# A change to a kernel

A Trainium2 kernel in raw Bass. Each change is traced through the code before it is run; then its result is given, and at the end why.

## The inputs

From the reference program:

~~~python
D_MODEL = 1024
BATCH = 1
SEQ = 512
DEPTH = 2
MIX_WIDTH = D_MODEL
MLA_HEADS = 8
MLA_NOPE_DIM = 64
MLA_ROPE_DIM = 32
MLA_V_DIM = 64
MLA_Q_LORA = 384
MLA_KV_LORA = 256
MLA_WIDTH = MLA_HEADS * MLA_V_DIM
ROPE_THETA = 10000.0
Q_BLOCK = 128
CONV_CH = MIX_WIDTH - MLA_WIDTH
CONV_GROUPS = 8
CONV_K = 31
IN_COLS = MLA_Q_LORA + MLA_KV_LORA + MLA_ROPE_DIM + 2 * CONV_CH
D_FF = 2816
FFN_CONV_K = 3
EPS = 1e-6
DEPTH_2 = 1
HEAD_DIM = 64
N_HEADS = D_MODEL // HEAD_DIM
NSA_HEADS = N_HEADS // 2
SWA_HEADS = N_HEADS - NSA_HEADS
NSA_KV = 2
NSA_GROUP = NSA_HEADS // NSA_KV
SWA_KV = 2
SWA_GROUP = SWA_HEADS // SWA_KV
MIX_WIDTH_2 = (NSA_HEADS + SWA_HEADS) * HEAD_DIM
SWA_WINDOW = 128
NSA_WINDOW = 512
CMP_LEN = 32
CMP_STRIDE = 16
CMP_HIDDEN = 256
SLC_BLOCK = 64
SLC_TOPK = 16
NSA_BRANCHES = 3
BAND_QBLOCK = 128
SLC_QCHUNK = 64
CONV_WIDTH = 3
RMS_EPS = 1e-6
NEG = -1e30
BIG = 1e9
IN_WIDTH = int(sum(IN_SIZES))
IN_SPLITS = [int(v) for v in np.cumsum(IN_SIZES)[:-1]]
def setup_inputs(seed=0):
    out = dict(first_inputs(seed))
    for name, value in second_inputs(seed + 1).items():
        if name != "x":
            out[name + "_2"] = value
    return out
def setup_inputs(seed=0):
    import zlib
    import numpy as np
    out = dict(_drawn_inputs(seed))
    spreads = {}
    factors = {'g_mix': 5.745,
     'g_q': 8.0,
     'g_kv': 8.0,
     'g_conv_ln': 4.236,
     'b_conv_ln': 3.011,
     'g_ffn': 3.615,
     'b_dw_ffn': 2.997,
     'swa_sinks_2': 5.153,
     'conv_b_2': 3.495,
     'b_dw_conv': 3.233}
    for name, (base, spread) in spreads.items():
        noise = np.random.default_rng([zlib.crc32(name.encode()), seed]).standard_normal(out[name].shape)
        drawn = base * np.exp(spread * noise) if base else spread * noise
        out[name] = __import__('jax').numpy.asarray(drawn.astype(out[name].dtype))
    for name, factor in factors.items():
        out[name] = (out[name] * factor).astype(out[name].dtype)
    return out
~~~

## The kernel

This version passes the check below. Parts that the changes do not touch are left out, as marked.

~~~python
import concourse.bass as bass
from concourse import mybir
from contextlib import ExitStack, contextmanager
import numpy as np
P = 128
D, SEQ, DEPTH = 1024, 512, 2
KD = D // P
NT = SEQ // P
EPS = 1e-6
H, NOPE, ROPE, VD = 8, 64, 32, 64
HQ = NOPE + ROPE
QL, KVL = 384, 256
# ... lines 13 to 20 left out
RAW = 4
# ... lines 22 to 30 left out
SLABS = S_DN + 4 * KD
GROUPS = SLABS // RAW
assert SLABS % RAW == 0 and sum(DN_K) == KF
# ... lines 34 to 62 left out
H2, HD2, KV2 = 8, 64, 2
# ... lines 64 to 68 left out
ROPED = [("kc", 0, 512), ("ks", 0, 768), ("kw", 0, 1024), ("kx", 0, 1816)] + \
    [("qn", j, j * HD2) for j in range(4)] + [("qx", j, 1304 + j * HD2) for j in range(4)]
# ... lines 71 to 73 left out
VG, VG_K = 384 + NG, 2
JS = CL // 2
NV, NCMP = KD // VG_K, 2 * JS // 4
# ... lines 77 to 79 left out
AT2 = {slab: n for n, slab in enumerate(SEQ2)}
T_BANK = (0, 1, 0, 1, 0, 1, 2, 3, 0, 1, 0, 2, 7)
S2_O = len(SEQ2)
assert sorted(SEQ2) == sorted([("t", i) for i in range(len(T_ORDER))] + [("v", i) for i in range(NV)] + [("c", i) for i in range(NCMP)])
# ... lines 84 to 86 left out
    same = [m for m in range(n) if (SEQ2[m][0] == "c") == (SEQ2[n][0] == "c") and (SEQ2[n][0] == "c" or ring2(m) == ring2(n))]
# ... lines 88 to 93 left out
G2 = DEPTH * GROUPS
SC_CMP, SC_SLC, SC_WIN, SC_SWA = range(4)
PAIRS = H2 // 2
# ... lines 97 to 122 left out
NCP = 32
K_EYE, K_CMP, K_DIAG, K_PREV, K_ROWV, K_INVF, K_TURN, K_SIGN, K_COS, K_SIN = (
    0, 128, 256, 384, 512, 637, 638, 639, 640, 1152)
assert K_DIAG == K_CMP + NT * NCP
# ... lines 127 to 129 left out
        self.sem, self.before, self.per = sem, before, per
# ... lines 131 to 134 left out
        self.eng, self.sem, self.base, self.n, self.total = eng, sem, 0, 0, 0
# ... lines 136 to 142 left out
        outer, before = self.base + self.n, self.total
# ... lines 144 to 148 left out
def build(nc, A, out):
# ... lines 150 to 152 left out
    with ctx:
# ... lines 154 to 161 left out
        raw = sb("raw", [P, RAW, SLAB])
# ... lines 163 to 194 left out
        def at(name, shape, off, dt=f32):
# ... lines 196 to 198 left out
        KB = 1024
# ... lines 200 to 234 left out
        ct_all = at("ct_all", [P, NT, PAIRS, P], 38 * KB)
# ... lines 236 to 243 left out
        cs = at("cs", [P, 2, NT * PAIRS, NCP], 28 * KB)
        mixp = at("mixp", [P, KD, SEQ], 0)
        mix = at("mix", [P, KD, SEQ], 68 * KB)
        hid = at("hid", [P, 4, 2 * NCP], 84 * KB)
        kcT = at("kcT", [P, 2 * NCP], 85 * KB)
        vcn = at("vcn", [P, KV2 * HD2], 85 * KB + 512)
        w2k = at("w2k", [P, 2, 2 * HD2], 86 * KB)
        w2v = at("w2v", [P, 2, HD2], 87 * KB)
# ... lines 252 to 262 left out
        raw_ready = [sem(f"raw_ready{i}") for i in range(RAW)]
        def tally(name, before=0, per=0):
            return Tally(sem(name), before, per)
        hi_ready = tally("hi_ready", 0, SLABS)
        lo_ready = tally("lo_ready", RAW, SLABS)
        slab_used = tally("slab_used", 0, SLABS)
# ... lines 269 to 279 left out
        ssq_done = tally("ssq_done", 1, Q_DN)
        sum_hi, sum_lo = tally("sum_hi", 0, 7), tally("sum_lo", 0, 7)
        stat_done = tally("stat_done", 0, 6)
# ... lines 283 to 342 left out
        flat_done = tally("flat_done")
# ... lines 344 to 384 left out
        def slot(n0, k, n):
            return raw[:, n0 % RAW, 0:k * n].rearrange("p (k n) -> p k n", k=k)
# ... lines 387 to 394 left out
        def split_aps(g, n0):
# ... lines 396 to 398 left out
            half = ROPE // 2
            if n0 == S_UQ - 1:
# ... lines 401 to 404 left out
                return [(dst(0, ROPE), src(0, ROPE)), (dst(ROPE, ROPE + half), src(half, ROPE)),
                        (dst(ROPE + half, 2 * ROPE), src(0, half))]
# ... lines 407 to 414 left out
        def _(sp):
            def load(g, n0, dst, src):
                if n0 not in JOINED or isinstance(g, int):
                    sp.wait_ge(lo_ready.sem, g * RAW + (n0 + (n0 + 1 in JOINED and not isinstance(g, int)) - RAW + 1 + lo_ready.before))
                sp.dma_start(dst, src).then_inc(raw_ready[n0 % RAW], 16)
# ... lines 420 to 461 left out
            for p, (kind, i) in enumerate(SEQ2):
                if p == 6:
                    sp.wait_ge(x_done.sem, x_done.at(DEPTH, 0))
                    for dst, t in ((w2k[:, :, 0:HD2], 0), (w2k[:, :, HD2:], 0), (w2v[:, :, :], 1)):
                        sp.dma_start(dst, A["cmp_w2_2"][0, t].rearrange("(m p) n -> p m n", p=P)).then_inc(w2_ready, 16)
                if kind == "t":
# ... lines 468 to 471 left out
                    load(G2, p, slot(p, KD, P)[:, :, 0:HD2], d_in2[:, :, c:c + HD2])
                    sp.dma_start(slot(p, KD, P)[:, :, HD2:P], d_in2[:, :, c + PAIRS * HD2:c + (PAIRS + 1) * HD2])\
# ... lines 474 to 484 left out
            for n, (k0, j) in enumerate([(PAIRS, j) for j in range(4)] + [(0, m // 2) for m in O_ORDER[::2]]):
                to = slot(S2_O + n, PAIRS, 2 * P)
                of = A["w_out_2"][0].rearrange("(z e c p) n -> z e p c n", z=2, e=2, c=PAIRS)[k0 // PAIRS]
                load(G2, S2_O + n, to[0:HD2, :, :], of[0, :, :, j * 2 * P:(j + 1) * 2 * P])
                sp.dma_start(to[HD2:P, :, :], of[1, :, :, j * 2 * P:(j + 1) * 2 * P]).then_inc(o2_ready[n], 16)
# ... lines 490 to 499 left out
        def _(pe):
            mm = nc.tensor.matmul
            def mm3(o, w, m, start, stop):
                (wh, wl), (mh, ml) = w, m
                mm(o, wh, mh, start=start, stop=False)
                mm(o, wh, ml, start=False, stop=False)
                return mm(o, wl, mh, start=False, stop=stop)
            def slab_ready(g, n0):
                pe.wait_ge(lo_ready.sem, g * RAW + (n0 + 1 + lo_ready.before))
            def sum_parts(L, n, of, slot, to=None, start=True, stop=True):
                pe.wait_ge(sum_lo.sem, sum_lo.at(L, n + 1))
                to = STAT if to is None else to
                mm(to[:, :], ones_r[:, :], of[:, slot, 0, :], start=start, stop=False)
                last = mm(to[:, :], ones_r[:, :], of[:, slot, 1, :], start=False, stop=stop)
                if stop:
                    last.then_inc(stat_done.sem, 1)
            def sums(L, n_ready, n_free):
# ... lines 517 to 519 left out
                mm(STAT[:, :], ones[:, :], ssq[:, :], start=True, stop=False)
                pe.wait_ge(ssq_done.sem, ssq_done.at(L, n_ready))
                mm(STAT[:, :], ones[:, :], sq[:, :], start=False, stop=True).then_inc(stat_done.sem, 1)
# ... lines 523 to 540 left out
            def up_slab(g, L, i, s, s0, order, k0, between=None):
# ... lines 542 to 551 left out
                last.then_inc(slab_used.sem, 1)
# ... lines 553 to 555 left out
            def down(g, L, i, s0, xn, behind=None):
                for s in range(8):
# ... lines 558 to 567 left out
                    last.then_inc(slab_used.sem, 1)
                    if behind:
                        behind(s)
            with pe.Fori(0, DEPTH) as L:
                g = L * GROUPS
                for i, (kind, j) in enumerate(IN_ORDER):
# ... lines 574 to 594 left out
                    last.then_inc(slab_used.sem, 1)
                pe.wait_ge(c_copy.sem, c_copy.at(L, KQ + KKV))
                for j in range(H // 2):
# ... lines 598 to 610 left out
                    last.then_inc(slab_used.sem, 1)
# ... lines 612 to 614 left out
                for i in range(H // 2):
# ... lines 616 to 622 left out
                    last.then_inc(kp_done.sem if i < H // 2 - 1 else slab_used.sem, 1)
                def scores(u):
# ... lines 625 to 635 left out
                    for e in range(2):
                        mm(S_B[u % 2][e][:, :], qT[:, 2 * c + e, t * P:(t + 1) * P], kT[:, 2 * c + e, :],
# ... lines 638 to 642 left out
                for t in range(NT):
                    tok = slice(t * P, (t + 1) * P)
# ... lines 645 to 648 left out
                    for k in range(KKV):
                        last = mm3(bank[V_B[t]][:, :], (c_hi[:, KQ + k, tok], c_lo[:, KQ + k, tok]),
                                   [z[:, k, :] for z in w], k == 0, k == KKV - 1)
                    last.then_inc(vp_done.sem if t < NT - 1 else slab_used.sem, 1)
# ... lines 653 to 665 left out
                def values(u):
# ... lines 667 to 670 left out
                    for k in range(NT):
                        for e in range(2):
                            h = 2 * c + e
                            last = mm(O_B[c % 2][e * VD:(e + 1) * VD, t * P:(t + 1) * P], vN[:, k, h * VD:(h + 1) * VD],
# ... lines 675 to 701 left out
                wo(1, 0, KC - 1, KC).then_inc(slab_used.sem, 1)
                for m in range(2, KD - 2):
# ... lines 704 to 706 left out
                    if m % 2 == 1:
                        last.then_inc(slab_used.sem, 1)
# ... lines 709 to 713 left out
                wo(KD - 1, 0, 0, KC).then_inc(slab_used.sem, 1)
                for i, m in enumerate(O_ORDER):
# ... lines 716 to 721 left out
                    last.then_inc(o_even.sem if i % 2 == 0 else slab_used.sem, 1)
# ... lines 723 to 735 left out
            def turned_slab(p, i, between=None):
# ... lines 737 to 755 left out
                last.then_inc(slab_used.sem, 1)
            def value_slab(p, i):
                w = parts2(p, VG_K, VG)
                for t in range(NT):
                    tok = slice(t * P, (t + 1) * P)
                    for kk in range(VG_K):
                        k = i * VG_K + kk
                        last = mm3(VG_B[t][:, 0:VG], (h_hi[:, k, tok], h_lo[:, k, tok]),
                                   (w[0][:, kk, :], w[1][:, kk, :]), k == 0, k == KD - 1)
                last.then_inc(slab_used.sem, 1)
            def hidden_slab(p, i):
# ... lines 767 to 775 left out
                last.then_inc(slab_used.sem, 1)
            def root_columns():
                pe.wait_ge(rr_done.sem, 1)
                for t in range(NT):
                    last = mm(bank[6][:, t:t + 1], zr[0:1, 0, t * P:(t + 1) * P], ones[0:1, 0:1], start=True, stop=True)
                last.then_inc(rcol_mm.sem, 1)
            def cmp_turn(t):
                pe.wait_ge(hidc_done.sem, t + 1)
                for m in range(2):
                    last = nc.tensor.transpose(bank[6 + t][:, m * 2 * NCP:(m + 1) * 2 * NCP], hidc[0:2 * NCP, t, m * P:(m + 1) * P],
                                               const[0:2 * NCP, K_EYE:K_EYE + 2 * NCP])
                last.then_inc(hid_t.sem, 1)
            def cmp_keys():
                pe.wait_ge(w2_ready, 48)
                pe.wait_ge(hid_done.sem, 2)
                for m in range(2):
                    last = mm(bank[4][:, 0:2 * NCP], w2k[:, m, :], hid[:, m, :], start=m == 0, stop=m == 1)
                last.then_inc(kv_mm.sem, 1)
            def cmp_values():
                pe.wait_ge(hid_done.sem, 4)
                pe.wait_ge(sw_done.sem, 9)
                for m in range(2):
                    last = mm(bank[1][0:2 * NCP, 0:HD2], hid[:, 2 + m, :], w2v[:, m, :], start=m == 0, stop=m == 1)
                last.then_inc(kv_mm.sem, 1)
            def half(h):
                return slice(h % 2 * HD2, (h % 2 + 1) * HD2)
            def cmp_scores():
                pe.wait_ge(kv_done.sem, 2)
                pe.wait_ge(rope_done.sem, 8)
                for t in range(NT):
                    for c in range(PAIRS):
                        o = (t % 2 * PAIRS + c) * 2 * NCP
                        last = mm(C_B[t // 2][:, o:o + 2 * NCP], qn[:, c, t * P:(t + 1) * P], kcT[:, :], start=True, stop=True)
                    if t % 2 == 1:
                        last.then_inc(cs_mm.sem, 1)
            def cmp_turned(t):
                pe.wait_ge(coef_done.sem, t // 2 + 1)
                if t >= 2:
                    pe.wait_ge(ct_done.sem, t - 1)
                for c in range(PAIRS):
                    h = (t % 2 * PAIRS + c) * 2
                    last = nc.tensor.transpose(CT_B[t % 2][0:2 * NCP, c * P:(c + 1) * P],
                                               cs[:, t // 2, h:h + 2, :].rearrange("p h n -> p (h n)"), eye)
                last.then_inc(ct_mm.sem, 1)
            def turn_between(k):
                if 3 <= k < 3 + NT:
                    cmp_turned(k - 3)
            for p, (kind, i) in enumerate(SEQ2):
                slab_ready(G2, p)
                if kind == "t":
                    turned_slab(p, i, turn_between if i == len(T_ORDER) - 1 else None)
                elif kind == "v":
                    value_slab(p, i)
                else:
                    hidden_slab(p, i)
                if (kind, i) == ("t", 3):
                    root_columns()
                if (kind, i) == ("t", 6):
                    cmp_turn(0)
                if (kind, i) == ("t", 7):
                    cmp_keys()
                if (kind, i) == ("c", 7):
                    cmp_scores()
                    cmp_turn(1)
                if (kind, i) == ("t", 10):
                    cmp_values()
            pe.wait_ge(sinks_ready, 16)
            def scores2(u):
                b, c, t = UNITS[u]
                q, k = {SC_SLC: (qn, "ks"), SC_WIN: (qn, "kw"), SC_SWA: (qx, "kx")}[b]
                k0, n = keys_of(b, t)
                if u >= 2:
                    pe.wait_ge(e_done.sem, e_done.at(N, 2 * (u - 1)))
                if u == 0:
                    pe.wait_ge(kv_done.sem, 4)
                    pe.wait_ge(sw_done.sem, 10)
                if u == 1:
                    pe.wait_ge(sw_done.sem, 11)
                if b == SC_SWA and t == 0:
                    pe.wait_ge(rope_done.sem, len(ROPED) - PAIRS + 1 + c)
                o = S2_B[u % 2]
                c0 = first_col(b, t)
                for e in range(2):
                    mm(o[e][:, c0:c0 + n * P], q[half(e), c, t * P:(t + 1) * P],
                       k2[k][half(e), k0 * P:(k0 + n) * P], start=True, stop=False)
                for e in range(2):
                    if n == 2 and b == SC_SWA:
                        last = mm(o[e][:, 0:2 * P], eye_b[:, :], band_b[:, :], start=False, stop=True)
                    else:
                        last = mm(o[e][:, c0 + (n - 1) * P:c0 + n * P], eye_b[:, :], band_b[:, P:2 * P], start=False, stop=True)
                    if sink_new(u):
                        last = mm(o[e][:, 2 * P:2 * P + 1], eye, sinks[:, c + PAIRS * e:c + PAIRS * e + 1], start=True, stop=True)
                    last.then_inc(s_done.sem, 1)
            def turn2(u):
                b, c, t = UNITS[u]
                n = keys_of(b, t)[1]
                pe.wait_ge(r_done.sem, r_done.at(N, 2 * (u + 1)))
                for j in range(0, n, 2):
                    hv = HALVES[u] + j // 2
                    if hv >= 2:
                        pe.wait_ge(pt_done.sem, pt_done.at(N, hv - 1))
                    for k in range(j, min(j + 2, n)):
                        for e in range(2):
                            last = nc.tensor.transpose(bank[4 + hv % 2][:, (k % 2 * 2 + e) * P:(k % 2 * 2 + e + 1) * P],
                                                       pr2[:, u % 3, e, k * P:(k + 1) * P], eye)
                    last.then_inc(t_done.sem, 1)
            def values2(u):
                b, c, t = UNITS[u]
                k0, n = keys_of(b, t)
                v0 = {SC_SLC: 0, SC_WIN: 1, SC_SWA: 2}[b] * P
                o = bank[O_BANK[chunk_of(u)]]
# ... lines 887 to 892 stand in the diff
                    for n_ahead in banked_ahead(u):
                        pe.wait_ge(y_done.sem, y_done.at(N, n_ahead))
                    if chunk_of(u) == (SC_WIN, 3):
                        pe.wait_ge(rstd_done.sem, rstd_done.at(N, 3))
                pe.wait_ge(pt_done.sem, pt_done.at(N, HALVES[u + 1]))
                for k in range(n):
                    for e in range(2):
# ... lines 900 to 906 stand in the diff
                    scores2(s)
                if 2 <= s < len(UNITS) + 2:
                    turn2(s - 2)
                if s >= 3:
                    values2(s - 3)
                if s == U_MID + 5:
                    sums(N, PAIRS + 1, 2)
            def out_part(m, z, k0, k1):
                w = parts(S2_O + 4 * z + (m // 2 if z == 0 else O_ORDER.index(m) // 2), PAIRS, 2 * P)
                for k in range(k0, k1):
                    kk = k if z else PAIRS + k
                    last = mm3(bank[m][:, :], [p[:, k, m % 2 * P:(m % 2 + 1) * P] for p in w],
                               (h_hi[:, kk, :], h_lo[:, kk, :]), z == 0 and k == 0, z == 1 and k == PAIRS - 1)
                return last
            pe.wait_ge(op_lo.sem, op_lo.at(N, PAIRS))
            for m in range(KD):
                if m % 2 == 0:
                    slab_ready(G2, S2_O + m // 2)
                if m == 6:
                    pe.wait_ge(y_done.sem, y_done.at(N, 7))
                if m == 7:
                    pe.wait_ge(rstd_done.sem, rstd_done.at(N, 4))
                if m == 3:
                    out_part(m, 0, 0, 2)
                    pe.wait_ge(y_done.sem, y_done.at(N, 8))
                    pe.wait_ge(rstd_done.sem, rstd_done.at(N, 3))
                    sum_parts(N, SUM_NSA, s_nsa, 0)
                last = out_part(m, 0, 2 if m == 3 else 0, PAIRS)
                if m % 2 == 1:
                    last.then_inc(slab_used.sem, 1)
            for i, m in enumerate(O_ORDER):
                if i % 2 == 0:
                    slab_ready(G2, S2_O + 4 + i // 2)
                for k in range(PAIRS):
                    if i == 0:
                        pe.wait_ge(op_lo.sem, op_lo.at(N, PAIRS + k + 1))
                    last = out_part(m, 1, k, k + 1)
                last.then_inc(o2_even.sem if i % 2 == 0 else slab_used.sem, 1)
            n_mix = 2 * (PAIRS + 1) + KD - 1
            pe.wait_ge(ssq_done.sem, ssq_done.at(N, n_mix - 1))
            pe.wait_ge(rstd_done.sem, rstd_done.at(N, 4))
            mm(STAT[:, :], ones[:, :], ssq[:, :], start=True, stop=False)
            pe.wait_ge(ssq_done.sem, ssq_done.at(N, n_mix))
            mm(STAT[:, :], ones[:, :], sq[:, :], start=False, stop=False)
            for c in range(2):
                pe.wait_ge(mixsq_done.sem, c + 1)
                last = mm(STAT[:, :], ones[:, :], xsq[:, c, :], start=False, stop=c == 1)
            last.then_inc(stat_done.sem, 1)
            pe.wait_ge(rstd_done.sem, rstd_done.at(N, 5))
            w = [parts(S2_UP + s, KD, P) for s in range(2)]
            for s in range(2):
                slab_ready(G2, S2_UP + s)
                pe.wait_ge(z_done.sem, z_done.at(N, s - 3))
            def up_chunk(s, k):
                last = mm3(bank[s][:, :], (w[s][0][:, k, :], w[s][1][:, k, :]), (h_hi[:, k, :], h_lo[:, k, :]),
                           k == 0, k == KD - 1)
                if k == KD - 1:
                    last.then_inc(slab_used.sem, 1)
            for k in range(KD):
                pe.wait_ge(xsq_done.sem, k + 1)
                last = mm(STAT[:, :], ones[:, :], xsq[:, k % 4, :], start=k == 0, stop=k == KD - 1)
                last.then_inc(xsq_used.sem if k < KD - 1 else stat_done.sem, 1)
                pe.wait_ge(op_lo.sem, op_lo.at(N, KD + k + 1))
                up_chunk(0, k)
                if k >= 4:
                    up_chunk(1, k - 4)
            for k in range(KD - 4, KD):
                up_chunk(1, k)
            for s in range(2, 4):
                up_slab(G2, N, 0, s, S2_UP, range(KD), None)
            with pe.Fori(1, KF // 2) as i:
                up(i + G2, N, i, S2_UP, range(KD))
            with pe.Fori(0, KD // 2 - 1) as i:
                down(i * 2 + G2, N, i, S2_DN, 2 * KD)
            def turn_x(n):
                t, b = divmod(n, 2)
                if n >= 4:
                    pe.wait_ge(xt_done.sem, n - 3)
                for c in range(4):
                    last = nc.tensor.transpose(bank[n % 4][:, c * P:(c + 1) * P], x[:, 4 * b + c, t * P:(t + 1) * P], eye)
                last.then_inc(xt_t.sem, 1)
            pe.wait_ge(x_done.sem, x_done.at(N, 2 * KD))
            pe.wait_ge(zr_done.sem, zr_done.at(N, 2 * KF))
            down(G2 + KD - 2, N, KD // 2 - 1, S2_DN, 2 * KD, lambda s: turn_x(s))
            pe.wait_ge(xt_done.sem, 2 * NT)
            def turn_mix(t, c):
                return nc.tensor.transpose(bank[OUT_B[t][c // 4]][:, c % 4 * P:(c % 4 + 1) * P], mixg[:, c, t * P:(t + 1) * P], eye)
            pe.wait_ge(mixg_done.sem, KD - 1)
# ... lines 995 to 1004 left out
            for t in range(NT):
                tok = slice(t * P, (t + 1) * P)
                mm(STAT[:, t:t + 1], ssq[:, tok], ones[:, 0:1], start=True, stop=False)
                last = mm(STAT[:, t:t + 1], tz[:, 3, tok], ones[:, 0:1], start=False, stop=True)
# ... lines 1009 to 1019 left out
        def _(act):
# ... lines 1021 to 1025 left out
            def split(L, g, n0):
                act.wait_ge(raw_ready[n0 % RAW], (g + (n0 // RAW + 1)) * 16)
                if isinstance(g, int) and g == G2 and SPL <= n0 < S2_O:
# ... lines 1029 to 1033 left out
                    act.wait_ge(slab_used.sem, G2 * RAW + before2(n0) + 1)
                    A_(halves2(n0)[0], raw[:, n0 % RAW, :], ACT.Copy).then_inc(hi_ready.sem, 1)
# ... lines 1036 to 1040 left out
                if n0 >= SPL:
                    act.wait_ge(slab_used.sem, g * RAW + (n0 - SPL + 1))
# ... lines 1043 to 1104 left out
            with link.loop(DEPTH, 5) as L:
                g = L * GROUPS
                for i, (kind, j) in enumerate(IN_ORDER):
# ... lines 1108 to 1117 left out
                    if kind == "c":
                        act.wait_ge(slab_used.sem, g * RAW + (S_IN + i + 1))
# ... lines 1120 to 1153 left out
                for j in range(H // 2):
# ... lines 1155 to 1159 left out
                    act.wait_ge(slab_used.sem, g * RAW + (S_UQ + j + 1))
# ... lines 1161 to 1163 left out
                for i in range(H // 2):
                    if i < H // 2 - 1:
                        act.wait_ge(kp_done.sem, kp_done.at(L, i + 1))
                    else:
                        act.wait_ge(slab_used.sem, g * RAW + (S_UKV + 1))
# ... lines 1169 to 1202 left out
                for t in range(NT):
# ... lines 1204 to 1207 left out
                    else:
                        act.wait_ge(slab_used.sem, g * RAW + (S_UKV + 2))
# ... lines 1210 to 1285 left out
            def step2(n0):
                split(N, G2, n0 + SPL)
                act.wait_ge(slab_used.sem, G2 * RAW + n0 + 1)
            def copied(i):
# ... lines 1290 to 1292 left out
                sc = HD2 ** -0.5 if kind[0] == "q" else 1.0
# ... lines 1294 to 1313 left out
            def hidden_out(t):
                A_(hidc[0:2 * NCP, t, :], bank[6 + t][0:2 * NCP, 0:CHID], ACT.Gelu_apprx_tanh).then_inc(hidc_done.sem, 1)
            def turned_out(t):
                act.wait_ge(hid_t.sem, t + 1)
                for m in range(2):
                    A_(hid[:, 2 * t + m, :], bank[6 + t][:, m * 2 * NCP:(m + 1) * 2 * NCP], ACT.Copy).then_inc(hid_done.sem, 1)
            for p, (kind, i) in enumerate(SEQ2):
# ... lines 1321 to 1333 left out
                if (kind, i) == ("t", 11):
                    act.wait_ge(kv_mm.sem, 2)
                    for e in range(2):
                        A_(vcn[e * NCP:(e + 1) * NCP, e * HD2:(e + 1) * HD2], bank[1][e * NCP:(e + 1) * NCP, 0:HD2],
# ... lines 1338 to 1343 left out
                act.wait_ge(slab_used.sem, G2 * RAW + p + 1)
# ... lines 1345 to 1363 left out
                if (kind, i) == ("t", 7):
                    act.wait_ge(kv_mm.sem, 1)
                    act.wait_ge(flat_done.sem, 2)
                    for e in range(2):
                        A_(kcT[e * HD2:(e + 1) * HD2, e * NCP:(e + 1) * NCP], bank[4][e * HD2:(e + 1) * HD2, e * NCP:(e + 1) * NCP],
# ... lines 1369 to 1371 left out
                if (kind, i) == ("t", 11):
                    for t in range(NT):
                        act.wait_ge(ct_mm.sem, t + 1)
                        A_(ct_all[0:2 * NCP, t, :, :], CT_B[t % 2][0:2 * NCP, :].rearrange("p (c n) -> p c n", c=PAIRS),
                           ACT.Copy).then_inc(ct_done.sem, 1)
            for s in range(len(UNITS) + 2):
# ... lines 1378 to 1404 left out
                if s == U_MID + 6:
                    inv_root(N, 3, 0, H2 * HD2)
# ... lines 1407 to 1412 left out
            inv_root(N, 4, 1, H2 * HD2)
# ... lines 1414 to 1419 left out
            for i, m in enumerate(O_ORDER):
                if i % 2 == 0:
                    act.wait_ge(o2_even.sem, i // 2 + 1)
                else:
                    if i < KD - 1:
                        split(N, G2, S2_O + 4 + i // 2 + SPL)
                    act.wait_ge(slab_used.sem, G2 * RAW + S2_O + 4 + i // 2 + 1)
# ... lines 1427 to 1455 left out
        def _(dve):
# ... lines 1457 to 1460 left out
            def split(g, n0):
                dve.wait_ge(hi_ready.sem, g * RAW + (n0 + 1))
                if isinstance(g, int) and g == G2 and SPL <= n0 < S2_O:
                    hi, lo = halves2(n0)
                    v.tensor_tensor(lo, raw[:, n0 % RAW, :], hi.bitcast(f32), ALU.subtract).then_inc(lo_ready.sem, 1)
# ... lines 1466 to 1485 left out
            for n in range(RAW):
# ... lines 1487 to 1537 left out
            def up(g, L, i, s0, shifts, tap, n_root, ahead=False):
                for j in range(2):
                    for s in (2 * j, 2 * j + 1):
                        if ahead and s == 0:
                            split(g, s0 + s + SPL)
                        dve.wait_ge(slab_used.sem, g * RAW + (s0 + s + 1))
# ... lines 1544 to 1564 left out
            def down2(g, i, splits):
                for s in range(8):
                    if s < splits:
                        split(g, S2_DN + s + SPL)
                    if s % 4 == 3:
                        m = s // 4
                        dve.wait_ge(slab_used.sem, g * RAW + (S2_DN + s + 1))
# ... lines 1572 to 1577 left out
            with link.loop(DEPTH, 2 + KC + 2 * KF) as L:
# ... lines 1579 to 1596 left out
                for i, (kind, j) in enumerate(IN_ORDER):
# ... lines 1598 to 1600 left out
                    if kind == "g":
                        dve.wait_ge(slab_used.sem, g * RAW + (S_IN + i + 1))
# ... lines 1603 to 1609 left out
                    if kind == "r":
                        dve.wait_ge(slab_used.sem, g * RAW + (S_IN + i + 1))
# ... lines 1612 to 1635 left out
                for j in range(H // 2):
                    split(g, S_UQ + j + SPL)
                    dve.wait_ge(slab_used.sem, g * RAW + (S_UQ + j + 1))
# ... lines 1639 to 1708 left out
                for i, m in enumerate(O_ORDER):
                    if i % 2 == 0:
                        dve.wait_ge(o_even.sem, o_even.at(L, i // 2 + 1))
                    else:
                        dve.wait_ge(slab_used.sem, g * RAW + (S_O + 4 + i // 2 + 1))
# ... lines 1714 to 1724 left out
                with dve.Fori(0, KD // 2) as i:
                    for s in range(8):
                        if s % 4 == 3:
                            m = s // 4
                            dve.wait_ge(slab_used.sem, g * RAW + (i * 8 + (S_DN + s + 1)))
# ... lines 1730 to 1740 left out
            def blocks(t):
                src = (kc_rot, vc_raw)[t][:, :].rearrange("p (c j a) -> p a j c", j=CS // 2, a=2)
                for a in range(2):
                    for hd in range(KV2):
                        for e in range(2):
                            v.tensor_copy(xe[a * 64:(a + 1) * 64, t, e * (CS // 2):(e + 1) * (CS // 2), hd * NCP:hd * NCP + NC],
                                          src[hd * 64:(hd + 1) * 64, a, :, e:e + NC])
                for hd in range(KV2):
                    v.memset(xe[:, t, 0:JS, hd * NCP + NC:(hd + 1) * NCP], 0.0)
# ... lines 1750 to 1752 left out
                v.tensor_tensor(xe[:, t, 0:JS, :], xe[:, t, 0:JS, :], pe_cols.to_broadcast([P, JS, 2 * NCP]),
# ... lines 1754 to 1772 left out
            def cmp_front():
                mask = const[:, K_CMP:K_CMP + NT * NCP].rearrange("p (t o c) -> p t o c", t=NT, o=1)
                for z in range(2):
                    dve.wait_ge(cs_mm.sem, z + 1)
                    last = v.tensor_tensor(cs[:, z, :, :].rearrange("p (t h) n -> p t h n", t=2),
                                           C_B[z][:, :].rearrange("p (t h n) -> p t h n", t=2, h=H2),
                                           mask[:, 2 * z:2 * z + 2, :, :].to_broadcast([P, 2, H2, NCP]), ALU.add)
# ... lines 1780 to 1783 left out
                for z in range(2):
                    v.tensor_tensor(cs[:, z, :, :], cs[:, z, :, :],
                                    cm[:, z, :].rearrange("p (h o) -> p h o", o=1).to_broadcast([P, NT * PAIRS, NCP]),
                                    ALU.subtract).then_inc(cs_sub.sem, 1)
            def cmp_back():
# ... lines 1789 to 1801 left out
                for z in range(2):
                    v.tensor_tensor(cs[:, z, :, :], cs[:, z, :, :],
                                    coef[:, z, :].rearrange("p (h o) -> p h o", o=1).to_broadcast([P, NT * PAIRS, NCP]),
                                    ALU.mult).then_inc(coef_done.sem, 1)
            v.memset(kcT[:, :], 0.0).then_inc(flat_done.sem, 1)
            v.memset(vcn[:, :], 0.0).then_inc(flat_done.sem, 1)
# ... lines 1808 to 1937 left out
        def _(pool):
            p = nc.gpsimd
            link = Link(pool, pool_link)
            p.memset(rows[:, :, :], 0.0).then_inc(fixed_p.sem, 1)
            def first(a, b, op):
                p.tensor_tensor(ssq[:, :], a, b, op).then_inc(ssq_done.sem, 1)
            def add(a, n):
                pool.wait_ge(ssq_done.sem, n)
                p.tensor_tensor(ssq[:, :], ssq[:, :], a, ALU.add).then_inc(ssq_done.sem, 1)
            def square(chunk, n):
                pool.wait_ge(ssq_done.sem, n)
                link(p.tensor_tensor(sq[:, :], chunk, chunk, ALU.mult))
                p.tensor_tensor(ssq[:, :], ssq[:, :], sq[:, :], ALU.add).then_inc(ssq_done.sem, 1)
            def square_last(chunk, n):
                pool.wait_ge(ssq_done.sem, n)
                p.tensor_tensor(sq[:, :], chunk, chunk, ALU.mult).then_inc(ssq_done.sem, 1)
            def zero(L, stat):
                pool.wait_ge(stat_done.sem, stat_done.at(L, stat))
                one = ones[:, 0:1].to_broadcast([P, SEQ])
                first(one, one, ALU.subtract)
            def squares(L, n0, count, chunk, ready, stat, whole):
                zero(L, stat)
                for c in range(count):
                    ready(c)
                    (square if whole or c < count - 1 else square_last)(chunk(c), ssq_done.at(L, n0 + c))
            def scaled(L, i, m):
                pool.wait_ge(xf_done.sem, xf_done.at(L, i * 2 + (m + 1)))
                pool.wait_ge(s2_done.sem, s2_done.at(L, i * 2 + m))
                p.tensor_tensor(ssq2[:, :], ssq2[:, :], zr[:, m, :], ALU.add).then_inc(s2_done.sem, 1)
            def squares_down(L, chunk, stat, n0, nx, last):
                if last:
                    one = ones[:, 0:1].to_broadcast([P, SEQ])
                    link(p.tensor_tensor(ssq2[:, :], one, one, ALU.subtract))
                zero(L, stat)
                with link.loop(KD // 2 - 1, 2) as i:
                    for m in range(2):
                        pool.wait_ge(x_done.sem, x_done.at(L, i * 2 + (nx + m + 1)))
                        square(chunk(i, m), ssq_done.at(L, i * 2 + (n0 + m)))
                        if last:
                            scaled(L, i, m)
                for c in range(KD - 2, KD - (not last)):
                    pool.wait_ge(x_done.sem, x_done.at(L, nx + c + 1))
                    square(chunk(KD // 2 - 1, c % 2), ssq_done.at(L, n0 + c))
                    if last:
                        scaled(L, KD // 2 - 1, c % 2)
            pool.wait_ge(fixed.sem, 1)
            with link.loop(DEPTH, KD + 1) as L:
                pool.wait_ge(stat_done.sem, stat_done.at(L, 1))
                pool.wait_ge(ve_done.sem, ve_done.at(L, 1))
                pool.wait_ge(csq_done.sem, csq_done.at(L, 1))
                first(csq[:, 0, :], zr[:, 1, :], ALU.add)
                for c in range(1, KQ):
                    pool.wait_ge(csq_done.sem, csq_done.at(L, c + 1))
                    add(csq[:, c, :], ssq_done.at(L, c))
                pool.wait_ge(stat_done.sem, stat_done.at(L, 2))
                pool.wait_ge(ve_done.sem, ve_done.at(L, 2))
                pool.wait_ge(csq_done.sem, csq_done.at(L, KQ + 1))
                first(csq[:, KQ, :], zr[:, 1, :], ALU.add)
                for c in range(KQ + 1, KQ + KKV):
                    pool.wait_ge(csq_done.sem, csq_done.at(L, c + 1))
                    add(csq[:, c % 4, :], ssq_done.at(L, c))
                def whole(c):
                    pool.wait_ge(tap_done.sem, tap_done.at(L, TAP_ORDER.index((c, TAPS - 1)) + 1))
                pool.wait_ge(stat_done.sem, stat_done.at(L, 3))
                whole(0)
                whole(1)
                first(cacc[:, 0, :], cacc[:, 1, :], ALU.add)
                for c in range(2, KC - 1):
                    whole(c)
                    add(cacc[:, c, :], ssq_done.at(L, Q_CKV + c - 1))
                pool.wait_ge(stat_done.sem, stat_done.at(L, 4))
                pool.wait_ge(cenq_done.sem, cenq_done.at(L, 2))
                first(tz[:, 0, :], tz[:, 1, :], ALU.add)
                for c in range(2, KC):
                    pool.wait_ge(cenq_done.sem, cenq_done.at(L, c + 1))
                    add(tz[:, c, :], ssq_done.at(L, Q_MEAN + c - 1))
                pool.wait_ge(stat_done.sem, stat_done.at(L, 5))
                pool.wait_ge(xs_done.sem, xs_done.at(L, 2))
                first(tz[:, 0, :], tz[:, 1, :], ALU.add)
                for c in range(2, KD):
                    pool.wait_ge(xs_done.sem, xs_done.at(L, c + 1))
# ... lines 2019 to 2024 stand in the diff
            n_mix = 2 * (PAIRS + 1)
            squares(N, n_mix + 1, KD - 2, lambda c: mix[:, O_ORDER[c], :], lambda c: pool.wait_ge(mix_done.sem, c + 1), 4, False)
            squares_down(N, lambda i, m: zr[:, m, :], 5, n_mix + KD, 2 * KD, False)
_INS = ["x", "positions", "g_mix", "w_in", "g_q", "w_uq", "g_kv", "w_ukv", "w_dw_conv", "b_dw_conv", "g_conv_ln",
        "b_conv_ln", "w_o", "g_ffn", "w_up", "w_dw_ffn", "b_dw_ffn", "w_down", "g_final", "w_in_2", "w_out_2",
        "attn_pre_norm_2", "attn_post_norm_2", "nsa_out_norm_2", "swa_out_norm_2", "cmp_pos_2", "cmp_w1_2",
        "cmp_w2_2", "swa_sinks_2", "ffn_pre_norm_2", "ffn_post_norm_2", "w_up_2", "conv_w_2", "conv_b_2",
        "w_down_2"]
def constants():
    k = np.zeros((P, KCOLS), np.float32)
    r = np.arange(P)
    k[:, K_EYE:K_EYE + P] = np.eye(P)
    k[:, K_DIAG:K_DIAG + P] = np.where(r[None, :] > r[:, None], -1e30, 0)
    k[:, K_PREV:K_PREV + P] = np.where(r[None, :] <= r[:, None], -1e30, 0)
    ends = np.arange(NC) * CS + CL - 1
    for t in range(NT):
        k[:, K_CMP + t * NCP:K_CMP + t * NCP + NC] = np.where(ends[None, :] <= t * P + r[:, None], 0, -1e30)
        k[:, K_CMP + t * NCP + NC:K_CMP + (t + 1) * NCP] = -1e30
    k[:, K_ROWV] = r >= CL - 1
    i = np.arange(ROPE // 2, dtype=np.float32)
    inv = (1.0 / (np.float32(10000.0) ** (i * 2 / np.float32(ROPE)))).astype(np.float32)
    k[:, K_INVF] = np.tile(inv, 8)
    k[0:32, K_TURN] = 0.25
    k[96:128, K_TURN] = 0.25
    k[:, K_SIGN] = 1
    k[48:64, K_SIGN] = -1
    k[64:80, K_SIGN] = -1
    half = HD2 // 2
    inv = (np.float32(10000.0) ** (-np.arange(half, dtype=np.float32) / np.float32(half))).astype(np.float32)
    a = np.arange(SEQ, dtype=np.float32)[None, :] * np.tile(inv, P // half)[:, None]
    k[:, K_COS:K_COS + SEQ] = np.cos(a)
    k[:, K_SIN:K_SIN + SEQ] = np.sin(a) * np.where(r % HD2 < half, -1, 1)[:, None]
    return k
def kernel(**inputs):
    import concourse.bacc as bacc
    from concourse.bass_utils import run_bass_kernel_spmd
    nc = bacc.Bacc("TRN2", target_bir_lowering=False, num_devices=1)
    arrays = {n: np.ascontiguousarray(inputs[n]) for n in _INS}
    arrays["consts"] = constants()
    aps = {n: nc.dram_tensor(f"in_{n}", a.shape, mybir.dt.from_np(a.dtype), kind="ExternalInput").ap()
           for n, a in arrays.items()}
    out = nc.dram_tensor("out", (1, SEQ, D), mybir.dt.float32, kind="ExternalOutput").ap()
    build(nc, aps, out)
    r = run_bass_kernel_spmd(nc, [{f"in_{n}": a for n, a in arrays.items()}], core_ids=[0])
    return r.results[0]["out"]
~~~

## The check

Each version is built for the chip and then run in the instruction-level simulator with its race detector on. The run must end, and the outputs must be finite and agree with the reference within bounds. A version can fail by a data race, a semaphore race, a deadlock, NaN or inf, wrong values, a read of memory that it has not written, or a refusal by the build. The simulator fills memory that was never written with NaN and refuses most reads of bytes that still belong to an earlier tile. The race detector takes semaphore waits and drains, with what follows from them, as order. Queue order serves between TensorE's matmuls and transposes, except in the row-tile case below; on another engine it does not order a compute instruction's write after an earlier compute instruction's read, whatever the distance. It also counts as data races, when nothing orders them, two engines on one PSUM bank and 32-partition quadrant, reads included; two matmuls from different row tiles of one tiling mode into one bank and quadrant; and two Pool instructions in which different Q7 cores both read or both write the same 16 partitions, the cores being counted from each operand's start partition. A wait on an engine's compute instruction covers its earlier compute instructions. Most reads of SBUF or PSUM bytes last written under another tensor's name are refused, padding included.

## Change 1, to the kernel above

~~~diff
--- before.py
+++ after.py
@@ -887,6 +887,7 @@
                 tok = slice(t * P, (t + 1) * P)
                 if u == 0:
                     pe.wait_ge(ct_done.sem, NT)
+                    pe.wait_ge(flat_done.sem, 3)
                 if t == 0 and b != SC_WIN:
                     if chunk_of(u) == (SC_SWA, 0):
                         pe.wait_ge(sw_done.sem, len(ROPED))
@@ -900,7 +901,8 @@
                         last = mm(o[half(e), tok], v2[:, k0 + k, v0 + e * HD2:v0 + (e + 1) * HD2], pt2[:, u % 2, 2 * k + e, :],
                                   start=b != SC_WIN and k == 0, stop=b == SC_SWA and k == n - 1)
                 if b == SC_WIN:
-                    last = mm(o[:, tok], vcn[0:2 * NCP, :], ct_all[0:2 * NCP, t, c, :], start=False, stop=True)
+                    for e in range(2):
+                        last = mm(o[half(e), tok], vcn[:, e * HD2:(e + 1) * HD2], ct_all[:, t, c, :], start=False, stop=True)
                 last.then_inc(o_done.sem, 1)
             for s in range(len(UNITS) + 3):
                 if s < len(UNITS):
@@ -2019,6 +2021,8 @@
                     add(tz[:, c % 4, :], ssq_done.at(L, Q_VAR + c - 1))
                 squares_down(L, lambda i, m: x[:, bass.ds(i * 2 + m, 1), :].rearrange("p a n -> p (a n)"), 6, Q_O + 1, KD, True)
             N = DEPTH
+            pool.wait_ge(slab_used.sem, G2 * RAW + AT2["c", NCMP - 1] + 1)
+            p.memset(ct_all[2 * NCP:P, :, :, :], 0.0).then_inc(flat_done.sem, 1)
             squares(N, 1, PAIRS, lambda c: yw[:, c, :], lambda c: pool.wait_ge(y_done.sem, y_done.at(N, CHUNKS.index((SC_SWA, c)) + 1)), 2, False)
             squares(N, PAIRS + 2, PAIRS, lambda c: yn[:, c, :],
                     lambda c: pool.wait_ge(y_done.sem, y_done.at(N, CHUNKS.index((SC_WIN, c)) + 1)), 3, True)
~~~

### Trace

1. The diff, hunk by hunk.
- Hunk 1, PE `values2`, at `u == 0`: adds `pe.wait_ge(flat_done.sem, 3)`.
- Hunk 2, PE `values2`, `b == SC_WIN`: one matmul over K = 64 becomes two, e = 0 and 1, into `o[half(e), tok]`, with `vcn[:, e*64:(e+1)*64]` stationary and `ct_all[:, t, c, :]` moving, both on partitions 0..127. `o_done` moves to the second.
- Hunk 3, Pool: waits `slab_used` for the last "c" slab, then memsets `ct_all[64:128]` and increments `flat_done`.

2. Shapes and legality. `NCP = 32`, `HD2 = 64`, `KV2 = 2`. `vcn` is [128, 128]; each slice is [128, 64], so K = 128, M = 64. `ct_all[:, t, c, :]` is [128, 128], N = 128. Outputs start at partitions 0 and 64, as column tiles must. The Pool memset targets SBUF (`ct_all` at 38 KB), which GpSimd can write.

3. Values. ACT writes `vcn[e*32:(e+1)*32, e*64:(e+1)*64]`; `v.memset(vcn[:, :], 0.0)` covers all 128 rows. Rows 64..127 of `vcn` are 0 and meet the new zeros of `ct_all[64:128]`. Output partitions 0..63 take columns 0..63, partitions 64..127 take columns 64..127: the same sums as the old single matmul. Both keep `start=False`, so no written-bit is cleared.

4. PSUM between TensorE instructions. Both new matmuls use all 128 rows, like the `v2`/`pt2` matmuls before them, into different quadrants. No second row tile arises. The Trainium skill, "TensorE: Matmul & The Clock Gate", states that matmuls start and end in program order, so `last.then_inc(o_done.sem, 1)` on e = 1 covers e = 0.

5. Is `ct_all[64:128]` written under its name before the first read? Printed increments of `flat_done`: DVE memset of `kcT` (+1), DVE memset of `vcn` (+1), Pool memset (+1). The value 3 needs all three, and PE waits for it at u = 0, ahead of every SC_WIN unit in its queue. That wait orders the reads of both `ct_all[64:128]` and `vcn[64:128]`. Rows 0..63 stay under `pe.wait_ge(ct_done.sem, NT)`.

6. Earlier users of those bytes. `ct_all` is 4·4·128·4 = 8192 bytes, 38 KB to 46 KB. The printed neighbours miss it: `cs` spans 28 to 32 KB, `mixp` 0 to 16 KB. The Pool wait is for slab ("c", NCMP−1) consumed by PE, which covers that slab's reads. Which other tensor aliases 38..46 KB is declared in lines left out.

7. Cycle? Pool waits on `slab_used` for a slab of SEQ2; PE waits for 3 only after the whole SEQ2 loop. Pool's next work, `zero(N, 2)` and the `y_done` waits, feeds the later `sums(N, PAIRS + 1, 2)`. No printed PE wait up to the last "c" slab names a semaphore that Pool increments after the memset; the bodies of `turned_slab` and `hidden_slab` are left out.

8. Pool neighbours. The next instruction writes `ssq` on partitions 0..127 behind `pool.wait_ge(stat_done...)`. By the check's counting, the memset starting at partition 64 has core 0 on partitions 64..79, while the `ssq` write has core 4 there, and both write. The previous Pool instruction carries `ssq_done` or `s2_done`; whether a chain through PE orders it, and whether `stat_done.at(N, 2)` follows the wait for 3, depends on lines left out. A possible race, not shown.

9. The existing waiter on `flat_done`: `act.wait_ge(flat_done.sem, 2)` at ("t", 7), guarding ACT's copies into `kcT`. Before the change only DVE fed this semaphore, so 2 had one meaning. Now the value 2 can be DVE+DVE or DVE+Pool, unless the Pool increment is ordered after it.

10. Is it ordered? PE does `cmp_keys()` after ("t", 7) and `cmp_scores()` after ("c", 7). `cmp_scores` waits `kv_done >= 2` for `kcT`, which ACT writes after `kv_mm >= 1` from `cmp_keys`; so ("t", 7) precedes ("c", 7) in SEQ2. ACT's `kv_done` comes after its `flat_done >= 2` wait, but PE takes that wait only after slab ("c", 7) has incremented `slab_used`. `cmp_turn(1)` follows ("c", 7) and needs the second hidden result, so ("c", 7) is the last "c" slab, the one Pool waits on. That increment is therefore not behind PE's wait for `kv_done`.

11. Indirect order. PE's `slab_ready(G2, p)` waits `lo_ready`, incremented by DVE's `split` after ACT's `hi_ready`. The DVE memsets stand before DVE's lines 1808 onward, and ACT splits ahead by SPL slabs. If the split for ("c", 7) stands after the memsets on DVE, the check's rule that a wait covers earlier instructions puts both DVE increments before Pool's. The placement of the splits, SEQ2 and SPL are left out. The memsets are printed directly after the helper definitions, ahead of the whole DVE section for this phase, where the splits for p ≥ SPL must be issued. A late slab such as ("c", 7) falls there, so the chain DVE memsets, `lo_ready`, PE slab, `slab_used`, Pool increment holds. The value 2 is then always DVE+DVE.

12. Weighing. Operands, values and first writes close. The semaphore suspicion of step 9 closes through step 11. The open items are the aliasing of step 6 and the Pool core pairing of step 8, neither shown to fail by printed lines. The riskiest new access is the Pool memset of `ct_all[64:128]`, ordered after by `pool.wait_ge(slab_used...)` and before its readers by `pe.wait_ge(flat_done.sem, 3)`. A pass is expected; a data race at that memset is the likeliest alternative.

Verdict before the run: it passes the check (chance of passing: 60 in 100).

### Result

The version failed with a data race.

~~~text
RaceCondition: Serialization hazard (Pool instruction with Q7 core 0 writing SBUF partitions 64-79 then Pool instruction with Q7 core 4 writing SBUF partitions 64-79): the earlier instruction is Pool instruction #94 and engine Pool is only synchronized with Pool instructions through #93 when the current instruction issues; two Q7 cores both reading, or both writing, the same 16 SBUF partitions at the same time can corrupt data and hang the Pool engine (seen on trn2 hardware). Make the Pool engine wait for the earlier instruction's completion before it issues the current one.
Earlier instruction:
I-10132 :  PL Memset wait:S[slab_used]>=230 out=[dt.float32@ct_all_87_set+131072:[[2048, 64], [1, 2048]]] mode=Const constant=0  update:S[flat_done]++1
Current instruction:
I-10134 :  PL TensorTensor wait:S[stat_done]>=14 out=[dt.float32@ssq_set:[[512, 128], [1, 512]]] in=[dt.float32@ones_set:[[128, 128], [0, 512]], dt.float32@ones_set:[[128, 128], [0, 512]]] op=AluOpType.subtract  update:S[ssq_done]++1
~~~

## Trying a fix

Step 8 found it: Pool #94, the `ct_all` memset (`slab_used` >= 230), has core 0 on partitions 64-79; the `ssq` subtract has core 4 there, waiting only for `stat_done` >= 14. Pool needs the memset's completion first, which its third `flat_done` increment supplies.

~~~diff
--- before.py
+++ after.py
@@ -2024,4 +2024,5 @@
             pool.wait_ge(slab_used.sem, G2 * RAW + AT2["c", NCMP - 1] + 1)
             p.memset(ct_all[2 * NCP:P, :, :, :], 0.0).then_inc(flat_done.sem, 1)
+            pool.wait_ge(flat_done.sem, 3)
             squares(N, 1, PAIRS, lambda c: yw[:, c, :], lambda c: pool.wait_ge(y_done.sem, y_done.at(N, CHUNKS.index((SC_SWA, c)) + 1)), 2, False)
             squares(N, PAIRS + 2, PAIRS, lambda c: yn[:, c, :],
~~~

The value 3 needs both printed DVE memsets and Pool's own, so the subtract issues after the memset completes. Neither DVE increment depends on later Pool work, so no cycle appears. The wait adds no increment, so every count stays. What remains is a hidden race on the `flat_done` value 2, or left-out aliases of `ct_all` and `vcn` rows 64 to 127. These weigh less than the evident cure. Chance of passing: 82 in 100.

The patched version passed the check.

The pass confirms that `pool.wait_ge(flat_done.sem, 3)` orders the `ssq` write behind the memset, though nothing was run on a chip. It cures the fault and keeps both half matmuls; only the overlap of the memset with Pool's next instruction is given up. No second fault over `flat_done` or the aliases showed. That 3 needs Pool's own increment assumes that no left-out line adds another.

## Why change 1 failed

The rule that decides the case comes from the check: two Pool instructions in which different Q7 cores both read or both write the same 16 partitions need an order between them, whatever the tensors, and the cores are counted from each operand's start partition. Here both write. In the kernel before the change the printed Pool neighbours here start at partition 0, so each partition keeps one core.

The message reports corruption and hangs on trn2; this kernel was not run on a chip.

The trace in hindsight. Step 8 named the exact pair and cores, then closed with "whether `stat_done.at(N, 2)` follows the wait for 3, depends on lines left out. A possible race, not shown." Printed lines decide it. Only a PE increment behind `pe.wait_ge(flat_done.sem, 3)` could carry the order, and that wait sits in `values2(0)`, at s = 3. The `stat_done` increment printed behind it in that loop is `sums(N, PAIRS + 1, 2)`, which waits for `ssq_done.at(N, 5)`. `zero(N, 2)` is the first of those five increments. So value 2 comes before that `sums`, or the passing kernel would deadlock, and nothing covers the memset. Step 12 then expected a pass with that race still open, though it named a data race at that memset as the likeliest alternative; the `slab_used` and `flat_done` waits that it cited do not order the next Pool instruction.

The semaphore suspicion of step 9 was no fault: the patched version keeps the same three increments and passes.

To carry over. When a Pool instruction is added whose operands start at other partitions than those of Pool instructions before or after it, count the cores of each pair. Where different cores both read or both write the same 16 partitions, even in different tensors, Pool must be ordered behind the earlier one's completion before it issues the later one; a wait held by a different engine counts only if a chain leads back to Pool.
